# A change to a kernel

A Trainium2 kernel in raw Bass. Each change is traced through the code before it is run; then its result is given, and at the end why.

## The inputs

From the reference program:

~~~python
D_MODEL = 1024
BATCH = 1
SEQ = 1024
DEPTH = 1
N_META = 16
D_CONV = D_MODEL
CONV_WIDTH = 31
HG_HEADS = 8
HG_DK = 128
HG_DV = D_MODEL // HG_HEADS
D_HK = HG_HEADS * HG_DK
D_HV = HG_HEADS * HG_DV
CHUNK = 64
EPS = 1e-6
SPLIT_SIZES = (D_CONV, D_CONV, D_CONV, D_HK, D_HK, D_HV, D_HV, D_MODEL, D_MODEL)
D_IN = D_CONV * 3 + D_HK * 2 + D_HV * 2 + D_MODEL * 2
_first_inputs = first_inputs
_narrow_inputs = first_inputs
LEFT_CHUNKS = 8
BAND = (LEFT_CHUNKS + 1) * CHUNK
ATT_HEAD_DIM = 64
ATT_HEADS = D_MODEL // 128
ATT_WIDTH = ATT_HEADS * ATT_HEAD_DIM
REL_CLIP = 128
CONV_CH = D_MODEL // 4
CONV_K = 3
SG_WIDTH = D_MODEL // 4
SG_GROUPS = 4
SG_GROUP_DIM = SG_WIDTH // SG_GROUPS
SG_BLOCK = 128
GROUP_DIM = 64
MIX_WIDTH = ATT_WIDTH + CONV_CH + SG_WIDTH
N_GROUPS = MIX_WIDTH // GROUP_DIM
IN_WIDTH = 3 * ATT_WIDTH + 3 * CONV_CH + 2 * SG_WIDTH
D_FF = 4 * D_MODEL
_first_inputs_2 = second_inputs
_narrow_inputs_2 = second_inputs
D_MIX = D_MODEL
OFF_Q = 0
def setup_inputs(seed=0):
    out = dict(first_inputs(seed))
    for name, value in second_inputs(seed + 1).items():
        if name != "x":
            out[name + "_2"] = value
    for name, value in third_inputs(seed + 2).items():
        if name != "x":
            out[name + "_3"] = value
    return out
def setup_inputs(seed=0):
    import zlib
    import numpy as np
    out = dict(_drawn_inputs(seed))
    spreads = {}
    factors = {'rel_bias_2': 2.765}
    for name, (base, spread) in spreads.items():
        noise = np.random.default_rng([zlib.crc32(name.encode()), seed]).standard_normal(out[name].shape)
        drawn = base * np.exp(spread * noise) if base else spread * noise
        out[name] = __import__('jax').numpy.asarray(drawn.astype(out[name].dtype))
    for name, factor in factors.items():
        out[name] = (out[name] * factor).astype(out[name].dtype)
    return out
~~~

## The kernel

This version passes the check below. Parts that the changes do not touch are left out, as marked.

~~~python
from contextlib import ExitStack
import numpy as np
import concourse.bass as bass
from concourse import mybir
F = mybir.dt.float32
FR = mybir.dt.float32r
I32 = mybir.dt.int32
ACT = mybir.ActivationFunctionType
ALU = mybir.AluOpType
AX = mybir.AxisListType.X
ADD, SUB, MUL, MAX, MIN = ALU.add, ALU.subtract, ALU.mult, ALU.max, ALU.min
COPY, SQUARE, EXP, SQRT = ACT.Copy, ACT.Square, ACT.Exp, ACT.Sqrt
# ... lines 13 to 41 left out
                  ("selB4", 512), ("tri", 128), ("tril_neg", 128),
                  ("inv", 16)):
    CONSTS[_name] = (_n, _w)
    _n += _w
NCONST = _n
HGRN, GATE, CONV, GATE_C, REC, CNV, OUT1 = 0, 24, 32, 64, 72, 80, 88
SGU, QKV, SHORT, OUT2, MLP2 = 100, 108, 120, 126, 138
GATES3, POOL3, OUT3, MLP3 = 144, 165, 169, 181
NSLAB = 194
def twice(a, b):
    return 2 * list(range(a, b))
FIRST_UPS = ((0, 0, 0), (1, 1, 0), (2, 2, 0), (3, 3, 0), (2, 2, 1), (3, 3, 1), (4, 1, 1), (5, 0, 1))
HELD = (2, 3)
WEIGHTS = [*range(92), *twice(92, 96), *twice(96, 100), *range(100, 122), *twice(122, 126), *range(126, 130), 127, 126,
           *twice(130, 134), *range(134, 155), *twice(155, 159), *range(159, 163), 160, 159, 163, *twice(164, 167)]
# ... lines 57 to 62 stand in the diff
PAIRS = 14
NUP = 7 * PAIRS
DOWN_PAIRS = {MLP2: PAIRS + 2, MLP3: PAIRS}
NDOWN = {base: 7 * n for base, n in DOWN_PAIRS.items()}
UP_ORDER = (1, 3, 2, 7, 6, 5, 4)
UPS = ((0, 1), (1, 1), (0, 2), (1, 2), (0, 3), (0, 7), (0, 6), (0, 5), (0, 4), (1, 3), (1, 7), (1, 6), (1, 5), (1, 4),
       *((j, p) for j in range(2, PAIRS) for p in UP_ORDER))
UP_AT = {up: n for n, up in enumerate(UPS)}
UP_ALONE = {1: (0, 0), 2: (0, 1), 4: (1, 1)}
UP_SUM = {5: ((1, 0), ADD, (1, 1)), 6: (5, SUB, (0, 0)), 3: ((0, 1), SUB, 6), 7: ((0, 0), SUB, (1, 0))}
# ... lines 73 to 79 stand in the diff
IN_ALONE = {2: (0, 0), 5: (1, 1)}
IN_SUM = {1: ((0, 0), ADD, (1, 1)), 3: ((0, 1), SUB, (1, 1)), 4: ((1, 0), SUB, (0, 0)), 6: ((0, 0), ADD, (0, 1)),
          7: ((1, 0), ADD, (1, 1))}
FOLDS = {1: (((0, 0), ADD), ((1, 1), ADD)), 2: (((1, 0), ADD), ((1, 1), SUB)), 3: (((0, 1), ADD), ((1, 1), ADD)),
         4: (((0, 0), ADD), ((1, 0), ADD)), 5: (((0, 0), SUB), ((0, 1), ADD)), 6: (((1, 1), ADD),),
         7: (((0, 0), ADD),)}
TAKEN = {2: "11", 6: "u1", 5: "u3", 7: "u2", 3: "12", 4: "21"}
FIRST_FOLD = {(0, 0): 4, (1, 0): 4, (1, 1): 2, (0, 1): 5}
def fast_product(base, n):
    return UPS[n][1] if n < NUP else DOWN_ORDER[(n - NUP) // DOWN_PAIRS[base]]
def products(base, ps):
    return [n for n in range(NUP, NUP + NDOWN[base]) if fast_product(base, n) in ps]
SUMMED = {base: products(base, W_SUM) for base in DOWN_PAIRS}
# ... lines 93 to 99 stand in the diff
DOWN_REST = tuple((e, k) for e in range(2) for k in range(4))
DOWN_FIRST = ((0, 0), (0, 1), (0, 2), (1, 0), (1, 1), (1, 2), (0, 3), (1, 3))
class Signal:
    def __init__(self, sem, at, draft):
        self.sem, self.at, self.draft, self.n = sem, at, draft, 0
    def tick(self, *key, by=1):
        self.n += by
        assert not self.draft or key not in self.at, key
        self.at[key] = self.n
        return self.sem, by
    def __call__(self, *key):
        return self.sem, (self.at.get(key, 1) if self.draft else self.at[key])
class Transfers:
    def __init__(self, signals):
        self.signals, self.n = signals, 0
# ... lines 115 to 120 left out
class Signals:
    def __init__(self, new):
        self.weight_in = [new("weight_in0"), new("weight_in1")]
# ... lines 124 to 148 left out
        self.fast, self.post, self.copied = new("fast_products"), new("fast_dve"), new("fast_copied")
# ... lines 150 to 185 left out
def pause(n):
    for _ in range(n):
        yield
# ... lines 189 to 203 left out
def program(nc, A, tables, draft):
# ... lines 205 to 210 left out
    raw = sb("raw", [P, 2, KT * 128])
# ... lines 212 to 302 left out
    with ExitStack() as s:
        hx = sb("hx", [P, 2, 3, 4, 512], FR, s)
        wsum = sb("wsum", [P, 4, 512], F, s)
        rawx = sb("rawx", [P, 2, KT * 128], F, s)
# ... lines 307 to 339 left out
    def spent(i):
        return c.gemm(i, 1 if i in DOWN or i - MLP2 in HELD or i - MLP3 in HELD else 0)
# ... lines 342 to 378 left out
    acct, Rt = (eight_of(hx_f[:, z, 2, :, :])[:, 0:T] for z in range(2))
    M0, M1 = META + 512, TM
    def places(a, b, x):
        return {1: (a[:, 0:4, META:M0], b[:, 0:4, META:M0]), 2: (a[:, 4:8, META:M0], b[:, 4:8, META:M0]),
                3: (a[:, 4:8, M0:M1], b[:, 4:8, M0:M1]), 4: (a[:, 0:4, M0:M1], b[:, 0:4, M0:M1]),
                7: (x[:, 0, 0, :, :], x[:, 1, 0, :, :]), 6: (x[:, 0, 1, :, :], x[:, 1, 1, :, :]),
                5: (x[:, 0, 2, :, :], x[:, 1, 2, :, :])}
    IN, PLAIN = places(hh, hl, hx), places(hh_f, hl_f, hx_f)
    which = {MLP2: 0, MLP3: 1}
    BANKS = {MLP2: (4, 5, 6, 7, 0, 1, 2, 3), MLP3: (0, 1, 2, 3, 4, 5, 6, 7)}
    def two(pair, z):
        return pair[z // 4][:, z % 4, :]
    def up_bank(base, n):
        return psum[:, BANKS[base][(n + 2) % 8], :]
# ... lines 393 to 404 stand in the diff
    CACHES = {MLP2: {(1, 1): (PLAIN[1], PLAIN[2]), (0, 0): (PLAIN[5], PLAIN[4])},
              MLP3: {(1, 1): (PLAIN[7], PLAIN[4]), (0, 0): (PLAIN[2], PLAIN[5])}}
    def cache(base, mk, t):
        a, b = CACHES[base][mk]
        return two(a, t) if t < 8 else two(b, t - 8)
# ... lines 410 to 416 stand in the diff
        return wsum[:, list(UP_SUM).index(p), :]
    def w_src(base, n):
        p = fast_product(base, n)
        if n < NUP:
            return w_block(base, n, UP_ALONE[p]) if p in UP_ALONE else up_sum(p)
        return wsum[:, SUMMED[base].index(n) % 4, :] if p in W_SUM else w_block(base, n, W_ALONE[p])
    RAW_AT, SLOT_AT = {MLP2: 7, MLP3: 3}, {MLP2: 3, MLP3: 1}
    def act_raw(base, m):
        return two(PLAIN[RAW_AT[base]], m % 8)
    def act_other(base, m):
        return two(PLAIN[6], LATE[base].index(m) % 8)
    def act_slot(base, z, m):
        return IN[SLOT_AT[base]][z][:, m % 4, :]
    def ups_past(base, p):
# ... lines 431 to 433 left out
    def six_entry(m, hf):
        q = ENTER[hf].index(m)
        return q, side_of(ub[:, 0, :], hf) if q == 0 else six_square(7 * hf + q - 1)
    def six_normed(k):
        return psum[:, BANKS[MLP2][2 + k % 2], :]
# ... lines 439 to 449 left out
    def product_done(base, n):
        pi, t = divmod(n - NUP, DOWN_PAIRS[base])
        if n >= NUP and t == DOWN_PAIRS[base] - 1:
            return c.fast("bank", base, pi, 3)
        return c.fast(base, n)
    def up_free(base, n):
        j, p = UPS[n]
        return c.post(TAKEN[p], base, j) if p in TAKEN else c.copied(base, n)
    def fold_done(base, pi, j):
        return c.post("fold", base, pi, j, len(FOLDS[DOWN_ORDER[pi]]) - 1)
    def slab_behind(i):
        return next((m for m in (MLP2, MLP3) if i in (m + 6, m + 7)), None)
    def acc_of(st):
        return {"n5": acc5, "v1": acc7, "n6": ub[:, 0, :]}.get(st, acct)
# ... lines 464 to 484 left out
    first_row = flat(psum[:, 5:8, :])[:, 512 - META:]
    KEEP_X = (6, 7, 4, 5, 0, 1, 2, 3)
    MIX_ORDER = (0, 1, 2, 3, 4, 6, 7, 5)
    CAT_ORDER = (0, 1, 2, 6, 7, 5, 3, 4)
    POOLS = (3, 2, 1, 0)
    def mixed(k):
        return c.at_act("mx", k) if k < 4 else c.gn_dve("y", k - 4, 1)
    def tensor():
        pe = nc.tensor
        side = Side()
        def grab(ring, key, until):
            x, old = ring.take(key, until)
            if old:
                pe.wait_ge(*old)
# ... lines 499 to 505 stand in the diff
            if 1 in only and (i, kw // 4) not in split_in:
                split_in.add((i, kw // 4))
                pe.wait_ge(*c.lo(i, kw // 4))
            a, b = wh[:, s, kw * 128:(kw + 1) * 128], wl[:, s, kw * 128:(kw + 1) * 128]
            if hd is not None:
                parts = [(pr[:, j, 0:REST], HEAD + j * REST, REST) for j in range(2)]
                lead = [(hd[:, 0:HEAD], 0, HEAD)]
                groups = [parts, lead] if first else [parts + lead]
            else:
                groups = [[(pr[:, j, :], off + j * 512, 512) for j in halves]]
            for z, g in enumerate(groups):
                if z and lead_free:
                    pe.wait_ge(*lead_free)
                for n, (w, x) in enumerate(((a, xh), (b, xh), (a, xl))):
# ... lines 520 to 548 left out
        def gemm_half(i, hf, until, ver=None, e=0):
# ... lines 550 to 636 left out
        def hgrn(h):
# ... lines 638 to 645 left out
            def level(lv, left, right):
                pe.wait_ge(*c.hg_dve("right", h, lv))
                for g in range(2):
                    x = grab(aux, ("A", h, lv, g), c.hg_dve("A", h, lv, g))
# ... lines 650 to 654 left out
                    ins.then_inc(*c.hg_pe.tick("A", h, lv, g))
# ... lines 656 to 668 left out
            def output(g):
                x = grab(aux, ("o", h, g), c.hg_act("o", h, g))
                pe.wait_ge(*c.hg_dve("A", h, LAST, g))
# ... lines 672 to 824 left out
        for hf in range(2):
# ... lines 826 to 873 left out
        def attention(j):
# ... lines 875 to 881 left out
            for n in range(10):
# ... lines 883 to 913 left out
                for hd in range(2):
                    if n >= 2:
# ... lines 916 to 918 left out
                        if hd == 0:
                            if n < 8:
                                pe.wait_ge(*c.at_dve("max", j, n, 1))
                            elif m:
                                pe.wait_ge(*c.at_dve("o", j, m - 1))
                        elif nk > 384:
# ... lines 925 to 938 left out
        for hf in range(2):
# ... lines 940 to 963 left out
            gemm_halves(i, [c.ev("cg", m, 0), c.ev("cg", m)])
            if m == 0:
                gemm_halves(i + 1, [c.ev_v("xh", m, 0), c.ev_v("xh", m)])
                gemm_halves(i + 2, [c.ev("bg", m, 0), c.ev("bg", m)])
                side.finish(job)
                side.add(tile_norm(0))
            else:
                pairs.only(psum[:, 0:2, :], psum[:, 2:4, :])
                pairs.freed = [c.at_act("mx", 3), c.ev("cg", 1)]
                gemm(i + 1, c.ev_v("xh", m))
                gemm(i + 2, c.ev("bg", m), last=True)
        side.drain()
        side.add(pause(1))
        side.add(tile_norm(1))
# ... lines 978 to 984 stand in the diff
                a = hf * 512 + n * 128
                ins = pe.matmul(x[:, n:n + 1], acc_of(st)[:, a:a + 128], ones[:, 0:1], start=True, stop=True)
            ins.then_inc(*c.tok.tick(st, hf))
            yield from pause(2)
            x = grab(aux, ("row", st, hf), c.nrm("ff2" if st == "n5" else "fin2", 7, hf))
            pe.wait_ge(*c.inv(st, hf))
            half_spread(st, hf, 0, x)
        for m in (2, 3):
            gemm(OUT2 + m, c.ev_v("x2", m))
        for hf in range(2):
            for m in range(4, 8):
                gemm_half(OUT2 + 4 * hf + m, hf, c.ev_v("x2", m, hf))
            side.drain()
            side.add(rest_square("n5", hf))
# ... lines 999 to 1003 left out
        def six_sums():
            x = down_bank(MLP2, 5, 0)
            pe.wait_ge(*fold_done(MLP2, 5, 0))
            pe.wait_ge(*c.acc_v("n6", ENTER[0][-1], 0))
# ... lines 1008 to 1010 left out
        def six_rows():
            pe.wait_ge(*fold_done(MLP2, 5, 1))
            pe.wait_ge(*c.inv("n6", 0))
            half_spread("n6", 0, 0, down_bank(MLP2, 5, 1))
        def fast_mlp(base):
            for n in range(NUP):
# ... lines 1017 to 1021 left out
                elif n == 2:
                    for point in pairs.freed:
                        pe.wait_ge(*point)
                elif n >= 8:
# ... lines 1026 to 1030 left out
                for w, y in ((a, xh), (a, xl), (b, xh)):
                    if w is b:
                        pe.wait_ge(*c.w_lo(base, n))
                    for k in range(4):
                        ins = pe.matmul(x, w[:, k * 128:(k + 1) * 128], y[:, k, :], start=(w is a and y is xh and k == 0),
                                        stop=(w is b and k == 3))
                ins.then_inc(*c.fast.tick(base, n))
            D = DOWN_PAIRS[base]
            for pi in range(7):
                for t in range(D):
                    n, m = NUP + D * pi + t, D * pi + t
                    if (base, pi, t) == (MLP2, 6, 4):
                        six_sums()
                    elif (base, pi, t) == (MLP2, 6, 7):
# ... lines 1045 to 1048 left out
                    for w, y in ((a, xh), (a, xl), (b, xh)):
                        if w is b:
                            pe.wait_ge(*c.w_lo(base, n))
                        for j in range(4):
                            if t == 0 and w is a and y is xh:
# ... lines 1054 to 1058 left out
                            ins = pe.matmul(down_bank(base, pi, j), w[:, j * 128:(j + 1) * 128], y,
                                            start=(t == 0 and w is a and y is xh), stop=(t == D - 1 and w is b))
                            if t == D - 1 and w is b:
# ... lines 1062 to 1066 left out
            pairs.freed = ([c.nrm("fin2", 7, 0), c.ev("fin2", 7)] if base == MLP2 else
# ... lines 1068 to 1097 left out
        first_ups(MLP2, "ff2")
        fast_mlp(MLP2)
        side.add(rest_square("n6", 1))
        for hf in range(2):
            for n in range(4):
                until = (c.ev("gates", hf), c.ev("pre", 0, 0, hf), c.ev("pre", 0, 1, hf), c.ev("v3", 0, hf))[n]
                gemm_half(GATES3 + 4 * hf + n, hf, until, "nx3" if n == 0 else None)
# ... lines 1105 to 1252 left out
        for hf in range(2):
# ... lines 1254 to 1271 left out
        last_downs(MLP3, 1)
        half_sums("v2", 1, grab(pairs, ("tok", "v2", 1), c.inv("v2", 1, "var"))[:, 0, :])
        x = grab(pairs, ("row", "v2", 1), c.nrm("v2", 5, 1))
        y = grab(pairs, ("row for gpsimd",), c.row("v2", 1))
        pe.wait_ge(*c.inv("v2", 1, "mean"))
        half_spread("v2", 1, 0, x[:, 0, :])
        pe.wait_ge(*c.inv("v2", 1))
        half_spread("v2", 1, 1, x[:, 1, :])
        half_spread("for gpsimd", 1, 0, y[:, 0, :])
        half_spread("for gpsimd", 1, 1, y[:, 1, :])
    def scalar():
        se = nc.scalar
        side = Side()
        done = [0]
        def split(n):
# ... lines 1287 to 1293 stand in the diff
                    for q in range(NUP + NDOWN[m] - 4, NUP + NDOWN[m]):
                        if w_slot(m, q) // 2 == s:
                            se.wait_ge(*product_done(m, q))
                elif i >= 2:
                    se.wait_ge(*spent(i - 2))
                se.activation(wh[:, s, :], raw[:, s, :], COPY).then_inc(*c.hi.tick(i))
        def slab(i):
            split(i + 1)
            side.turn(KT)
        def duo(i):
            split(i + 1)
            for e, n in duo_steps():
                if n == KT - 1:
                    split(i + e + 2)
                side.turn()
        def last_slab(i, ver, tiles, order=tuple(range(KT))):
            split(i + 1)
            for k in order[:-1]:
                side.turn()
                if k in tiles:
                    high(ver, k, *tiles[k])
# ... lines 1315 to 1320 left out
        def roots(st, slot, func, meta=False, **kw):
# ... lines 1322 to 1371 left out
        def hgrn(h):
# ... lines 1373 to 1399 left out
            se.wait_ge(*c.hg_pe("A", h, 2, 1))
# ... lines 1401 to 1407 left out
            se.wait_ge(*c.hg_pe("A", h, 3, 1))
# ... lines 1409 to 1478 left out
        def conv_norm():
# ... lines 1480 to 1486 left out
            for k in range(8):
# ... lines 1488 to 1491 left out
                elif k == 2:
                    se.wait_ge(*c.cv_dve("o", 7))
                elif k > 3:
# ... lines 1495 to 1539 left out
        for m in range(8):
# ... lines 1541 to 1550 left out
            elif m < 4:
                se.wait_ge(*c.stored("gc", m - 1))
            elif m < 6:
# ... lines 1554 to 1610 left out
        for m, tiles in ((5, (0, 1)), (6, (2, 3, 4)), (7, (5, 6))):
            split(OUT1 + m + 5)
            squares_out(m - 1, 1)
            for k in tiles:
# ... lines 1615 to 1693 left out
        for n, tiles in enumerate(((), (0, 1), (2, 3, 4), (5, 6, 7))):
            if n:
                split(SGU + n + 1)
            for k in tiles:
# ... lines 1698 to 1785 left out
        def w_high(base, n):
# ... lines 1787 to 1789 left out
            elif n < NUP or p in W_SUM:
                se.wait_ge(*c.w_sum(base, n))
            else:
                se.wait_ge(*c.block("cache", base, W_ALONE[p], (n - NUP) % DOWN_PAIRS[base]))
# ... lines 1794 to 1798 left out
        def first_ups(base, high, offset=None):
            early, late = (((0, 4), (1,), (2,), (6,)), (0, 4, 1, 2, 6)) if offset else (((),) * 4, ())
            for q, tiles in enumerate(((), (0, 1), (2, 3, 4), (5, 6, 7))):
                if q in (1, 2):
                    split(base + q + 1)
                for k in tiles:
# ... lines 1805 to 1808 left out
            for k in late:
                offset(k, 1)
            in_highs(base, 7)
            for q in range(4, 8):
                if q < 6:
                    se.wait_ge(*c.gemm(base + FIRST_UPS[q][0], 1))
                    split(base + q)
                if q == 7:
                    w_high(base, 0)
                    w_high(base, 1)
                relu_half(base, q)
                if q < 6:
                    in_highs(base, (6, 5)[q - 4])
        def act_high(base, m):
            se.wait_ge(*(c.a_sum(base, m) if m in LATE[base] else c.act(base, m)))
# ... lines 1824 to 1833 stand in the diff
                if k == 4:
                    for p in IN_ALONE:
                        se.wait_ge(*c.kept(MLP2, p, PAIRS - 2))
                if k < 4:
                    se.wait_ge(*c.post("fold", MLP2, 4, k, 0))
# ... lines 1839 to 1845 stand in the diff
                se.wait_ge(*c.acc_v("n6", ENTER[z][b + 1], z))
            se.activation(dst, side_of(X[:, k, :], hf), SQUARE).then_inc(*c.sq.tick("n6", k, hf))
        def six_high(k):
            x = six_normed(k)
            se.wait_ge(*c.nrm("fin2", k, 0))
            se.activation(side_of(X[:, k, :], 0), x, COPY).then_inc(*c.ev.tick("fin2", k))
            se.activation(hh[:, k, META:META + 512], x, COPY).then_inc(*c.h_hi.tick("nx3", k, 0))
        def six_turn(m):
            six_squares(m)
            t = m - 6 * DOWN_PAIRS[MLP2]
            if t == 7:
                se.wait_ge(*c.tok("n6", 0))
                se.activation(rr[:, 0, 0:4], down_bank(MLP2, 5, 0)[:, 0:4], SQRT, scale=1.0 / 1024,
                              bias=EPS).then_inc(*c.root.tick("n6", 0))
            elif 11 <= t < 15:
                six_high(2 * (t - 11))
                six_high(2 * (t - 11) + 1)
        def copy_out(base, n):
            j, p = UPS[n]
            se.wait_ge(*c.fast(base, n))
            if j > 1:
                se.wait_ge(*c.post(7, base, j - 2))
            elif j == 1:
# ... lines 1869 to 1878 left out
            se.wait_ge(*c.act("first", base, k, hf))
            se.activation(side_of(hdh[:, k, :], hf), PLAIN[4][hf][:, k, :], COPY).then_inc(*c.a_hi.tick("first", base, k, hf))
        def fast_mlp(base):
            for n in range(NUP + NDOWN[base]):
                if n > 1:
                    w_high(base, n)
                m = n - NUP
                if 4 <= n < NUP + 4 and UPS[n - 4][1] == 1:
                    copy_out(base, n - 4)
                if n == 4:
                    in_highs(base, 4)
                if m >= 0:
                    act_high(base, m)
                if base == MLP2:
# ... lines 1893 to 1899 stand in the diff
        split(OUT2 + 4)
        square("n5", 2, c.ev_v("x2", 2))
        split(OUT2 + 5)
        square("n5", 3, c.ev_v("x2", 3))
        for m in (5, 6, 7):
            split(OUT2 + m + 1)
            square("n5", m - 1, c.ev_v("x2", m - 1, 0), 0)
        square("n5", 7, c.ev_v("x2", 7, 0), 0)
        split(OUT2 + 9)
        half_mean_root("n5", 0)
        for m, tiles in ((5, (0, 1)), (6, (2, 3, 4)), (7, (5, 6))):
            split(OUT2 + m + 5)
            square("n5", m - 1, c.ev_v("x2", m - 1, 1), 1)
            for k in tiles:
                mlp_high(k, 0)
        square("n5", 7, c.ev_v("x2", 7, 1), 1)
        split(MLP2 + 1)
        mlp_high(7, 0)
        half_mean_root("n5", 1)
        first_ups(MLP2, mlp_high)
# ... lines 1920 to 1926 stand in the diff
            i = GATES3 + 4 * hf + n
            se.wait_ge(*c.gemm(i, 0))
            x = pairs.of(i, 0)[:, hf, :]
            if n == 0:
                se.activation(side_of(i_, hf), x[0:4, :], COPY)
                se.activation(side_of(f_, hf), x[32:36, :], COPY).then_inc(*c.ev.tick("gates", hf))
            elif n < 3:
                se.activation(pre[:, n - 1, 3 + 512 * hf:515 + 512 * hf], x, COPY).then_inc(*c.ev.tick("pre", 0, n - 1, hf))
            else:
                se.activation(v3[:, 0, 4 * hf:4 * hf + 4, 0:128], chunks(x, 4), COPY).then_inc(*c.ev.tick("v3", 0, hf))
        for n, tiles in enumerate(((), (0, 1), (2, 3, 4), (5, 6, 7))):
            if n:
                split(GATES3 + n + 1)
            for k in tiles:
# ... lines 1941 to 1975 left out
        def head_inputs(h, n):
# ... lines 1977 to 1983 left out
            elif n == 2:
# ... lines 1985 to 1995 left out
        for n in range(4):
            split(GATES3 + 4 + n + 1)
            if n == 1:
                gates_exps()
            elif n == 2:
# ... lines 2001 to 2130 left out
    def vector():
# ... lines 2132 to 2144 left out
        def inverse(st, slot, meta=False):
# ... lines 2146 to 2183 left out
        def hgrn_gate(h):
# ... lines 2185 to 2190 left out
            elif h >= 2:
# ... lines 2192 to 2215 left out
        def hgrn(h):
# ... lines 2217 to 2220 left out
            def keep(lv):
                m = masks[:, lv:lv + 1, :].to_broadcast([P, 4, 128])
                for g in range(2):
                    dst, src = chunks(Ab[:, g * 512:(g + 1) * 512], 4), chunks(aux.of("A", h, lv, g), 4)
                    ve.wait_ge(*c.hg_pe("A", h, lv, g))
                    if lv == 0:
                        if h == 0:
                            ve.wait_ge(*c.small("Ab"))
                        ve.tensor_copy(dst[0:64, :, 64:128], src[0:64, :, 64:128]).then_inc(*c.hg_dve.tick("A", h, lv, g))
                    else:
                        ve.wait_ge(*c.hg_dve("A", h, lv - 1, g))
                        ve.copy_predicated(dst, m.bitcast(I32), src).then_inc(*c.hg_dve.tick("A", h, lv, g))
# ... lines 2233 to 2472 left out
        for m, tiles in ((4, (0, 1, 2)), (5, (3, 4, 5)), (6, (6, 7)), (7, ())):
# ... lines 2474 to 2476 left out
            for k in tiles:
# ... lines 2478 to 2547 left out
        def attention(j):
            yield
            yield
            for n in range(10):
                if n < 8:
                    nk = keys(n)[0]
                    for hd in range(2):
# ... lines 2555 to 2560 left out
                        elif j:
# ... lines 2562 to 2670 left out
        def mlp_norm(k, hf):
            x = side_of(X[:, k, :], hf)
            ve.wait_ge(*(c.stored("xm2", k) if k < 4 else c.stored("xm2", k, hf)))
            ve.wait_ge(*c.bc("n5", hf, 0))
            ve.scalar_tensor_tensor(x, x, V("mlp_g2", k), aux.of("row", "n5", hf), MUL,
# ... lines 2676 to 2681 left out
        add_mean_square("n5", 1)
        mixed_in(3)
        add_mean_square("n5", 2)
        mixed_in(4, 0)
        add_mean_square("n5", 3)
        for m in (5, 6, 7):
            mixed_in(m, 0)
            add_mean_square("n5", m - 1, 0)
        add_mean_square("n5", 7, 0)
        mean_stats("n5", 0)
        for m, tiles in ((4, (0, 1, 2)), (5, (3, 4, 5)), (6, (6, 7)), (7, ())):
            mixed_in(m, 1)
            if m > 4:
                add_mean_square("n5", m - 1, 1)
            for k in tiles:
# ... lines 2697 to 2699 left out
        add_mean_square("n5", 7, 1)
        mlp_low(7, 0)
        mean_stats("n5", 1)
# ... lines 2703 to 2724 left out
        def up_weights(base, j, p):
# ... lines 2726 to 2732 left out
            for mk in (a, b):
                if mk in UP_SUM:
                    ve.wait_ge(*c.w_sum(base, UP_AT[j, mk]))
                xs.append(up_sum(mk) if mk in UP_SUM else w_block(base, n, mk))
            ve.tensor_tensor(up_sum(p), *xs, op).then_inc(*c.w_sum.tick(base, n))
        def w_add(base, n):
# ... lines 2739 to 2742 left out
            for mk in (a, b):
                ve.wait_ge(*(c.block("cache", base, mk, (n - NUP) % DOWN_PAIRS[base]) if mk[0] == mk[1] else c.block("one", base, n)))
# ... lines 2745 to 2750 left out
        def act_sum(base, m):
# ... lines 2752 to 2756 left out
            ve.tensor_tensor(x, x, act_other(base, m), IN_SUM[DOWN_ORDER[m // DOWN_PAIRS[base]]][1]).then_inc(*c.a_sum.tick(base, m))
        def six_add(k, hf):
            q, x = six_entry(k, hf)
            acc = side_of(ub[:, 0, :], hf)
            ve.wait_ge(*c.sq("n6", k, hf))
            if q > 1:
                ve.wait_ge(*c.acc_v("n6", ENTER[hf][q - 1], hf))
            ve.tensor_tensor(acc, acc, x, ADD).then_inc(*c.acc_v.tick("n6", k, hf))
        def six_norm(k):
# ... lines 2766 to 2768 left out
            else:
                ve.wait_ge(*fold_done(MLP2, 5, 2 + k))
            ve.scalar_tensor_tensor(six_normed(k), side_of(X[:, k, :], 0), V("fin_g2", k), down_bank(MLP2, 5, 1), MUL,
                                    MUL).then_inc(*c.nrm.tick("fin2", k, 0))
        def six_low(k):
            ve.wait_ge(*c.h_hi("nx3", k, 0))
            ve.tensor_tensor(hl[:, k, META:META + 512], six_normed(k), fp(hh[:, k, META:META + 512]),
                             SUB).then_inc(*c.h_lo_v.tick("nx3", k, 0))
        def six_turn(m):
            a, t = divmod(m, DOWN_PAIRS[MLP2])
            if a == 5 and t in (4, 5, 6, 8, 10, 12, 14):
                six_add({4: 5, 5: 6, 6: 7, 8: 0, 10: 1, 12: 2, 14: 3}[t], 0)
            elif a == 6:
                if t == 5:
                    mean_stats("n6", 0)
                elif 7 <= t < 12:
                    if t > 7:
                        six_low(2 * (t - 8))
                        six_low(2 * (t - 8) + 1)
# ... lines 2788 to 2795 stand in the diff
            ve.tensor_tensor(side_of(hdl[:, k, :], hf), PLAIN[4][hf][:, k, :], fp(side_of(hdh[:, k, :], hf)),
                             SUB).then_inc(*c.a_lo.tick("first", base, k, hf))
        def row_done(base, j, m):
            x = cbuf(j)[:, m, :]
            ve.scalar_tensor_tensor(x, x, 0.0, x, MAX, MUL).then_inc(*c.post.tick(("row 0", "row 1")[m], base, j))
            ve.wait_ge(*c.post(("row 0", "row 1")[m], base, j))
        def sum_of(base, j, q):
            a, op, b = IN_SUM[q]
            if j == 0 and q == 6 and base == MLP3:
                for k in range(KT):
                    ve.wait_ge(*c.stored("xm3", k))
            if j > 1:
                ve.wait_ge(*c.kept(base, q, j - 2))
            ve.tensor_tensor(hid_sum(j, q), hid_block(j, a), hid_block(j, b), op).then_inc(*c.post.tick(q, base, j))
        def hidden_sums(base, j, step):
            for q in {0: (6, 1), 1: (3,), 2: (4,), 3: (7,)}.get(step, ()):
                sum_of(base, j, q)
        def last_hidden(base, m):
# ... lines 2814 to 2816 left out
            elif m == 0:
                row_done(base, j, 1)
            elif m > 0:
                sum_of(base, j, (4, 7, 1, 3, 6)[m - 1])
        def hidden(base, n):
# ... lines 2822 to 2824 left out
            def add(out, a, b, key):
                ve.tensor_tensor(out, a, b, ADD).then_inc(*c.post.tick(key, base, j))
                ve.wait_ge(*c.post(key, base, j))
# ... lines 2828 to 2830 left out
            if p == 2:
# ... lines 2832 to 2834 left out
                elif j and base == MLP3:
# ... lines 2836 to 2838 left out
            elif p == 6:
                add(h[1, 0], h[1, 0], at[6], "u1")
            elif p == 5:
# ... lines 2842 to 2853 left out
        def fold(base, pi, j):
            p = DOWN_ORDER[pi]
# ... lines 2856 to 2858 left out
            for z, (mt, op) in enumerate(FOLDS[p]):
# ... lines 2860 to 2866 left out
                ins.then_inc(*c.post.tick("fold", base, pi, j, z))
        def fast_mlp(base):
# ... lines 2869 to 2882 left out
            D = DOWN_PAIRS[base]
            for n in range(NUP + NDOWN[base]):
# ... lines 2885 to 2890 left out
                if m < 0:
                    if 9 <= n < 14:
                        hidden_sums(base, 0, n - 9)
                    elif n >= 14:
                        hidden_sums(base, n // 7 - 1, n % 7)
                    hidden(base, n)
                act_sum(base, m + 5)
                if m >= -3 and m + 3 < NDOWN[base]:
                    act_low(base, m + 3)
                if -2 <= m < 6:
                    last_hidden(base, m)
                if m >= D and t in (1, 3, 5, 7):
                    fold(base, m // D - 1, t // 2)
                if base == MLP2:
                    six_turn(m)
                elif 0 <= m - 5 * PAIRS - 5 < 8:
                    first_low(base, m - 5 * PAIRS - 5)
# ... lines 2908 to 2915 stand in the diff
            for m in range(2 * HALVED[base]):
                i, e = down_at(base, m // 2), m % 2
                ve.wait_ge(*c.gemm(i, e))
                ve.tensor_tensor(X[:, m, :], X[:, m, :], flat(pairs.of(i, e)), ADD).then_inc(*c.ev_v.tick("dn", base, 7, m))
        def block_norm(k, hf):
            x = side_of(X[:, k, :], hf)
            ve.wait_ge(*c.bc("n6", hf, 0))
            ve.scalar_tensor_tensor(x, x, V("fin_g2", k), aux.of("row", "n6", hf), MUL,
                                    MUL).then_inc(*c.nrm.tick("fin2", k, hf))
        def block_low(k, hf):
            half_low("nx3", k, hf, side_of(X[:, k, :], hf))
        fast_mlp(MLP2)
        mean_stats("n6", 1)
        for k in range(KT):
# ... lines 2930 to 3126 left out
        def add_up(st, m, hf, first):
# ... lines 3128 to 3130 left out
            elif m > first:
# ... lines 3132 to 3318 left out
        half_stats("v2", 1)
        times(6, 0)
        minus(7, 0)
        times(7, 0)
        for k in range(6):
            minus(k, 1)
            if k > 1:
                times(k - 2, 1)
        times(4, 1)
        times(5, 1)
    def gpsimd():
        gp = nc.gpsimd
        side = Side()
        done = [0]
        def split(n):
# ... lines 3334 to 3340 stand in the diff
                    gp.tensor_tensor(wl[:, s, a], raw[:, s, a], fp(wh[:, s, a]), SUB).then_inc(*c.lo.tick(i, p))
        def slab(i):
            split(i + 1)
            side.turn(KT)
        def duo(i):
            split(i + 1)
            for e, n in duo_steps():
                if n == KT - 1:
                    split(i + e + 2)
                side.turn()
        def fast_mlp(base):
            split(base + 5)
            for n in range(NUP + NDOWN[base]):
                gp.wait_ge(*c.w_hi(base, n))
                gp.tensor_tensor(w_ring(wl, base, n), w_src(base, n), fp(w_ring(wh, base, n)), SUB).then_inc(*c.w_lo.tick(base, n))
# ... lines 3356 to 3381 left out
        def hgrn(h):
            ahead = h + 1 if h < 7 else None
            yield from pause(4)
            gp.wait_ge(*c.hg_pe("A", h, 0, 1))
            below(h, 4)
            yield from pause(2)
            gp.wait_ge(*c.hg_pe("A", h, 1, 1))
            below(h, LAST)
            yield from pause(9)
            if ahead:
                gp.wait_ge(*c.hg_dve("scan", ahead))
                gp.wait_ge(*c.hg_pe("A", h, 4, 1))
# ... lines 3394 to 3462 left out
        fast_mlp(MLP2)
        half_lows("nx3", GATES3 - 4, lambda k, hf: side_of(X[:, k, :], hf), (1,))
# ... lines 3465 to 3496 left out
        split(i + 6)
        first_values(1)
        for m in (4, 5, 6):
            add_value(m, 1)
        last_norm(6)
        last_norm(7)
    def sync():
        sp = nc.sync
        side = Side()
        done = [0]
        def fetch(n):
            while done[0] <= min(n, NSLAB - 1):
                i = done[0]
                done[0] += 1
# ... lines 3511 to 3521 stand in the diff
                sp.wait_ge(*before)
            sp.dma_start(out, in_).then_inc(*s.tick(*key, by=16))
        def block(key, out, in_):
            s, before = c.blocks.turn()
            if before:
                sp.wait_ge(*before)
            sp.dma_start(out, in_).then_inc(*s.tick(*key, by=16))
        def act(key, out, in_):
            s, before = c.acts.turn()
            if before:
                sp.wait_ge(*before)
            sp.dma_start(out, in_).then_inc(*s.tick(*key, by=16))
        def keep_hidden(key, out, in_):
            s, before = c.keeps.turn()
            if before:
                sp.wait_ge(*before)
# ... lines 3538 to 3544 stand in the diff
                    sp.wait_ge(*c.w_lo(base, UP_AT[j - 2, 4]))
                elif z == 0:
                    sp.wait_ge(*c.tok("n5" if base == MLP2 else "v1", 1))
                block(("up", base, j, z), (rawx, raw)[j % 2][:, s, :], A["wup"][which[base], 2 * j + z])
        def keep_block(base, j, p):
            sp.wait_ge(*c.post({2: "row 0", 5: "row 1"}.get(p, p), base, j))
            keep_hidden((base, p, j), HD[which[base], p - 1, j], hid_block(j, IN_ALONE[p]) if p in IN_ALONE else hid_sum(j, p))
        def keep_pair(base, j):
            for p in (2, 5, 6, 1, 3, 4, 7):
                keep_block(base, j, p)
        def down_step(base, m):
            pi, t = divmod(m, DOWN_PAIRS[base])
            n, p = NUP + m, DOWN_ORDER[pi]
            if p == 4:
                sp.wait_ge(*(ups_past(base, 1 if t < 8 else 2) if base == MLP2 else ups_past(base, 7 if t < 8 else 4)))
                block(("cache", base, (1, 1), t), cache(base, (1, 1), t), A["wdn"][which[base], 2 * t + 1, :, 512:1024])
            elif p == 1:
                sp.wait_ge(*c.fast(base, NUP - 1))
                block(("cache", base, (0, 0), t), cache(base, (0, 0), t), A["wdn"][which[base], 2 * t, :, 0:512])
            elif p != 3:
# ... lines 3565 to 3567 left out
                block(("one", base, n), stream(base, r), A["wdn"][which[base], a, :, b:b + 512])
# ... lines 3569 to 3590 left out
        def fast_mlp(base, name):
            up_pair(base, 0)
            fetch(base + 5)
            for q in range(8):
                i, u, hf = FIRST_UPS[q]
                sp.wait_ge(*c.ev("squared", base, u, hf))
                store(("ht", base, u, hf), side_of(HT[which[base], u], hf), up_half(q))
                if q == 3 and base == MLP3:
                    for k in (3, 5, 7, 0, 4, 1, 2, 6):
                        sp.wait_ge(*c.ev("v1", k, 1))
                        store(("xm3", k), XS[k], X[:, k, :])
                if q in (5, 6):
                    up_pair(base, 1, (q - 5,))
            for j in range(PAIRS - 1):
                if j + 2 < PAIRS:
                    up_pair(base, j + 2)
# ... lines 3607 to 3621 stand in the diff
                    load(("xl", base, k, hf), side_of(X[:, k, :], hf), side_of(XS[k], hf))
                if base == MLP3 and 0 <= m - 5 * PAIRS < 8:
                    first_in(base, m - 5 * PAIRS)
        def store(key, out, in_):
            s, before = c.stores.turn()
            if before:
                sp.wait_ge(*before)
            sp.dma_start(out, in_).then_inc(*s.tick(*key, by=16))
        def slab(i, last=False):
            fetch(i + 2)
            side.turn(KT - 1)
            if last:
                fetch(i + 3)
            side.turn()
        def duo(i):
# ... lines 3637 to 3641 left out
        for k in range(KT):
            load(("x", k), X0[:, k, :], A["xin"][k])
        load(("vec",), vec[:, :], A["vec"])
        load(("cst",), cst[:, 0:256], A["cst"][:, 0:256])
        fetch(1)
        load(("cst", "rest"), cst[:, 256:], A["cst"][:, 256:])
        sp.wait_ge(*c.h_lo_v("in", 6))
        sp.wait_ge(*c.h_lo_p("in", 7))
        load(("masks",), flat(masks[:, :, :]), A["masks"])
# ... lines 3651 to 3698 left out
        load(("xr", 0), xr_of(0), A["xin"][0][:, META:TM])
        duo(OUT1)
        for m in range(1, 4):
            sp.wait_ge(*(c.ev_v("out", m - 2) if m > 1 else c.ev_v("mrg", 7)))
            load(("xr", m), xr_of(m), A["xin"][m][:, META:TM])
        fetch(OUT1 + 5)
        tiles = [(m, hf) for hf in range(2) for m in range(4, 8)]
        for n, (m, hf) in enumerate(tiles):
            fetch(OUT1 + 6 + n)
            sp.wait_ge(*(c.ev_v("out", *tiles[n - 4]) if n > 3 else c.ev_v("out", 2 + n // 2)))
            load(("xr", m, hf), xr_of(m, hf), A["xin"][m][:, META + 512 * hf:META + 512 * hf + 512])
# ... lines 3710 to 3716 left out
        def biases(j):
            for hd in range(2):
                if j:
                    sp.wait_ge(*c.at_dve("max", j - 1, 7, hd))
                load(("bias", 2 * j + hd), bias[:, hd, :], A["bias"][2 * j + hd])
# ... lines 3722 to 3724 left out
        load(("sgw",), flat(sgw[:, :, :]), A["sgw"])
        load(("sgc",), flat(sgc[:, :, :]), A["sgc"])
# ... lines 3727 to 3755 left out
        fast_mlp(MLP2, "xm2")
        fetch(GATES3 + 4)
        for n in range(4):
            fetch(GATES3 + 5 + n)
# ... lines 3760 to 3763 left out
        load(("w_pool",), flat(wp[:, :, :]), A["w_pool"])
        for i in range(GATES3 + 8, POOL3 + 4):
# ... lines 3766 to 3775 left out
        for hf in range(2):
            for k in range(KT):
                sp.wait_ge(*c.ev("v2", k, hf))
                store(("out", k, hf), side_of(A["out"][k], hf), side_of(X[:, k, :], hf))
# ... lines 3780 to 3786 left out
def slabs(I):
    def cut(w, cols):
        return [w[:, c:c + 128].reshape(8, 128, 128).transpose(1, 0, 2).reshape(128, 1024) for c in cols]
    def mlp(up, down):
        d = down[0:512].reshape(4, 128, 4, 2, 128).transpose(2, 1, 3, 0, 4) if down is not None else ()
# ... lines 3792 to 3887 left out
def layout(I):
# ... lines 3889 to 3899 left out
    return {
# ... lines 3901 to 3905 left out
        "wts": np.stack(slabs(I)),
# ... lines 3907 to 3912 left out
_INS = ("xin", "wts", "wup", "wdn", "vec", "cst", "masks", "bias", "sgw", "sgc", "w_pool")
def kernel(**inputs):
# ... lines 3915 to 3919 left out
    for draft in (True, False):
        nc = bacc.Bacc("TRN2", target_bir_lowering=False, num_devices=1)
        A = {n: nc.dram_tensor("in_" + n, arrays["in_" + n].shape, F, kind="ExternalInput").ap() for n in _INS}
        A["out"] = nc.dram_tensor("out_y", [KT, P, T], F, kind="ExternalOutput").ap()
        program(nc, A, tables, draft)
# ... lines 3925 to 3927 left out
~~~

## The check

Each version is built for the chip and then run in the instruction-level simulator with its race detector on. The run must end, and the outputs must be finite and agree with the reference within bounds. A version can fail by a data race, a semaphore race, a deadlock, NaN or inf, wrong values, a read of memory that it has not written, or a refusal by the build. The simulator fills memory that was never written with NaN and refuses most reads of bytes that still belong to an earlier tile.

## Change 1, to the kernel above

~~~diff
--- before.py
+++ after.py
@@ -57,6 +57,8 @@
 HALVED = {MLP3: 1}
 def down_at(base, j, hf=0):
     return base + 6 + j + hf * (4 - HALVED[base])
+def place(i):
+    return (i + (i >= GATES3)) % 2
 def heads_at(h, n):
     return GATES3 + (8 if h == 0 else 5 + 4 * h + n)
 DOWN = {down_at(MLP3, j) for j in range(4)} | {down_at(MLP3, j, 1) for j in range(HALVED[MLP3], 4)}
@@ -73,7 +75,7 @@
 UP_IN = {7: ((1, 1), SUB, (0, 1)), 6: (7, ADD, (0, 0)), 5: ((0, 1), SUB, (0, 0)), 4: ((1, 0), SUB, 6)}
 SUM_TURN = {**{5: (1, (5,)), 6: (1, (6, 3)), 7: (1, (7,))},
             **{7 * j + z: (j + 1, ps) for j in range(1, PAIRS - 1) for z, ps in ((3, (5,)), (4, (6, 3)), (5, (7,)))}}
-DOWN_ORDER = (4, 7, 2, 1, 5, 3, 6)
+DOWN_ORDER = (4, 7, 2, 1, 5, 6, 3)
 W_ALONE = {3: (0, 0), 4: (1, 1)}
 W_SUM = {1: ((0, 0), ADD, (1, 1)), 2: ((1, 0), ADD, (1, 1)), 5: ((0, 0), ADD, (0, 1)), 6: ((1, 0), SUB, (0, 0)),
          7: ((0, 1), SUB, (1, 1))}
@@ -93,7 +95,7 @@
 STREAMED = {base: products(base, (5, 6, 2, 7)) for base in DOWN_PAIRS}
 LATE = {base: [m for m in range(NDOWN[base]) if m % DOWN_PAIRS[base] >= PAIRS and DOWN_ORDER[m // DOWN_PAIRS[base]] in IN_SUM]
         for base in DOWN_PAIRS}
-ENTER = ((4, 5, 6, 7, 0, 1, 2, 3), (0, 1, 2, 3, 4, 5, 6, 7))
+ENTER = ((4, 5, 6, 7, 0, 1, 2, 3), (0, 4, 1, 5, 2, 6, 3, 7))
 BEFORE = {"rec": CONV + 39, "cnv": REC + 7, "mrg": CNV + 7, "mix": SHORT + 5, "cat": POOL3 + 3}
 GP_TILES = (3, 5, 7)
 POOL_ORDER = (0, 1, 2, 6, 7, 3, 4, 5)
@@ -393,12 +395,12 @@
     def down_bank(base, pi, j):
         return psum[:, BANKS[base][j if pi % 2 else 4 + j], :]
     def w_slot(base, n):
-        return (n + 2 * (base % 2)) % 4
+        return (n + 2 * place(base)) % 4
     def w_ring(ring, base, n):
         z = w_slot(base, n)
         return ring[:, z // 2, z % 2 * 512:z % 2 * 512 + 512]
     def raw_slot(base, r):
-        return (r + 2 * (base % 2)) % 8
+        return (r + 2 * place(base)) % 8
     def stream(base, r):
         z = raw_slot(base, r)
         return (raw, rawx)[z // 4][:, z // 2 % 2, z % 2 * 512:z % 2 * 512 + 512]
@@ -410,7 +412,7 @@
     def w_block(base, n, mk):
         if n < NUP:
             j = UPS[n][0]
-            return (rawx, raw)[j % 2][:, (mk[0] + base) % 2, 512 * mk[1]:512 * mk[1] + 512]
+            return (rawx, raw)[j % 2][:, (mk[0] + place(base)) % 2, 512 * mk[1]:512 * mk[1] + 512]
         t = (n - NUP) % DOWN_PAIRS[base]
         return cache(base, mk, t) if mk[0] == mk[1] else stream(base, STREAMED[base].index(n))
     def up_sum(p):
@@ -499,7 +501,7 @@
             return x
         split_in = set()
         def three(pr, hd, i, k, kw, first, final, xh, xl, off, halves=(0, 1), lead_free=None, only=(0, 1, 2)):
-            s = i % 2
+            s = place(i)
             if 1 not in only and i not in split_in:
                 split_in.add(i)
                 pe.wait_ge(*c.hi(i))
@@ -978,7 +980,7 @@
         duo(OUT2, "mix", [c.ev_v("x2", 0), c.ev_v("x2", 1)], order=MIX_ORDER)
         side.drain()
         def rest_square(st, hf):
-            yield from pause(4)
+            yield from pause(4 if st == "n5" else 16)
             x = grab(aux, ("tok", st, hf), c.root(st, hf))
             pe.wait_ge(*c.acc_v(st, 7, hf))
             for n in range(4):
@@ -1287,7 +1289,7 @@
             while done[0] <= min(n, NSLAB - 1):
                 i = done[0]
                 done[0] += 1
-                s = i % 2
+                s = place(i)
                 se.wait_ge(*c.weight_in[s](i))
                 if slab_behind(i):
                     m = slab_behind(i)
@@ -1824,10 +1826,9 @@
             se.wait_ge(*(product_done(base, NUP + m - 4) if m > 3 else ups_past(base, SLOT_AT[base])))
             se.activation(act_slot(base, 0, m), act_raw(base, m), COPY).then_inc(*c.a_hi.tick(base, m))
         def six_squares(m):
-            for a, hf, tiles in ((5, 0, {3: 4, 4: 5, 5: 6, 6: 7, 7: 0, 9: 1, 11: 2, 13: 3}), (6, 1, {6: 0, 8: 1, 10: 2, 13: 3})):
-                k = tiles.get(m - a * DOWN_PAIRS[MLP2])
-                if k is not None:
-                    six_square_of(k, hf)
+            k = {3: 4, 4: 5, 5: 6, 6: 7, 7: 0, 9: 1, 11: 2, 13: 3}.get(m - 5 * DOWN_PAIRS[MLP2])
+            if k is not None:
+                six_square_of(k, 0)
         def six_square_of(k, hf):
             q, dst = six_entry(k, hf)
             if hf == 0:
@@ -1839,7 +1840,7 @@
                 else:
                     se.wait_ge(*c.post("fold", MLP2, 2, k - 4, 0))
             else:
-                se.wait_ge(*(c.post("fold", MLP2, 5, k, 0) if k < 4 else c.post("fold", MLP2, 6, k - 4, 0)))
+                se.wait_ge(*(c.post("fold", MLP2, 6, k % 4, k // 4)))
             r = 7 * hf + q - 1
             if q and r > 3:
                 z, b = divmod(r - 4, 7)
@@ -1893,7 +1894,9 @@
                     six_turn(m)
                 elif 0 <= m - 5 * PAIRS - 4 < 8:
                     first_high(base, m - 5 * PAIRS - 4)
-            split(base + 7)
+            split(base + 6)
+            if base == MLP3:
+                split(base + 7)
         split(OUT2 + 3)
         for m in (0, 1):
             square("n5", m, c.ev_v("x2", m))
@@ -1920,7 +1923,10 @@
         def in_high(k, hf):
             half_high("nx3", k, hf, side_of(X[:, k, :], hf), c.nrm("fin2", k, hf))
         fast_mlp(MLP2)
-        for k in range(4, 8):
+        six_square_of(0, 1)
+        six_square_of(4, 1)
+        split(GATES3 + 1)
+        for k in ENTER[1][2:]:
             six_square_of(k, 1)
         half_mean_root("n6", 1)
         def first_inputs(n, hf):
@@ -2788,8 +2794,6 @@
                     if t < 11:
                         six_norm(2 * (t - 7))
                         six_norm(2 * (t - 7) + 1)
-                elif t > 12:
-                    six_add(t - 12, 1)
         def first_low(base, q):
             k, hf = q // 2, q % 2
             ve.wait_ge(*c.a_hi("first", base, k, hf))
@@ -2908,8 +2912,10 @@
             for j in range(4):
                 fold(base, 6, j)
                 if base == MLP2 and j:
-                    six_add(3 + j, 1)
+                    for k in ENTER[1][max(1, 2 * j - 2):2 * j]:
+                        six_add(k, 1)
             if base == MLP2:
+                six_add(3, 1)
                 six_add(7, 1)
             ve.wait_ge(*fold_done(base, 6, 3))
         def whole_groups(base):
@@ -3334,7 +3340,7 @@
             while done[0] <= min(n, NSLAB - 1):
                 i = done[0]
                 done[0] += 1
-                s = i % 2
+                s = place(i)
                 gp.wait_ge(*c.hi(i))
                 for p in range(2):
                     a = slice(p * 512, (p + 1) * 512)
@@ -3511,11 +3517,11 @@
                 if slab_behind(i):
                     m = slab_behind(i)
                     for r in range(len(STREAMED[m]) - 8, len(STREAMED[m])):
-                        if raw_slot(m, r) // 2 == i % 2:
+                        if raw_slot(m, r) // 2 == place(i):
                             sp.wait_ge(*c.w_sum(m, STREAMED[m][r]))
                 elif i >= 2:
                     sp.wait_ge(*c.lo(i - 2, 1))
-                sp.dma_start(raw[:, i % 2, :], A["wts"][WEIGHTS[i]]).then_inc(*c.weight_in[i % 2].tick(i, by=16))
+                sp.dma_start(raw[:, place(i), :], A["wts"][WEIGHTS[i]]).then_inc(*c.weight_in[place(i)].tick(i, by=16))
         def load(key, out, in_):
             s, before = c.loads.turn()
             if before:
@@ -3538,7 +3544,7 @@
             sp.dma_start(out, in_).then_inc(*s.tick(*key, by=16))
         def up_pair(base, j, zs=(0, 1)):
             for z in zs:
-                s = (z + base) % 2
+                s = (z + place(base)) % 2
                 if j == 1:
                     sp.wait_ge(*c.lo(base + 4 + z, 1))
                 elif j:
@@ -3607,15 +3613,16 @@
                 keep_pair(base, j)
             last = {5: (2,), 6: (5,), 7: (4,), 8: (7,), 9: (1,), 10: (3,), 11: (6,)}
             back = [(4 * a + b, 0) for b in range(4) for a in range(2)] + [(k, 1) for k in (4, 5, 6, 7, 0, 1, 2, 3)]
+            first_back = DOWN_PAIRS[base] - (2 if base == MLP3 else 1)
             for m in range(NDOWN[base]):
                 down_step(base, m)
                 for p in last.get(m, ()):
                     keep_block(base, PAIRS - 1, p)
-                if m == 12:
+                if m == first_back:
                     for j in (PAIRS - 2, PAIRS - 1):
                         for p in range(1, 8):
                             sp.wait_ge(*c.kept(base, p, j))
-                if m >= 12 and back:
+                if m >= first_back and back:
                     k, hf = back.pop(0)
                     for key in [(name, k)] if k < 4 or base == MLP3 else [(name, k, z) for z in range(2)]:
                         sp.wait_ge(*c.stored(*key))
~~~

### Trace

1. The hunks in order.
- `place(i)` is new: slab parity that shifts by one from `GATES3` on.
- `DOWN_ORDER` swaps its last two products: 6 at pi 5, 3 at pi 6.
- `ENTER[1]` becomes (0,4,1,5,2,6,3,7).
- `w_slot`, `raw_slot`, `w_block`, `three`, both `split`s, `fetch` and `up_pair` use `place`: slots of `raw`, `rawx`, `wh`, `wl`, and `weight_in[0/1]`.
- `rest_square` pauses 16 turns for "n6".
- `six_squares` loses the hf 1 tiles, and `six_square_of` changes its hf 1 wait.
- Scalar `fast_mlp` ends with `split(base + 6)`, plus `base + 7` for MLP3. After MLP2 come squares 0 and 4, `split(GATES3 + 1)`, then the other six squares.
- Vector `six_turn` loses its hf 1 adds; the tail of its `fast_mlp` gains them.
- Sync's `back` loads start at 15 for MLP2 and 12 for MLP3.

2. Parity. place(143)=143%2=1 and place(144)=145%2=1, place(145)=0, place(146)=1. The i to i-2 pairing breaks only at 144 and 145. Those are MLP2+6 and MLP2+7, which `slab_behind` catches, so they do not use the i-2 branch. 146 waits on `c.lo(144,1)`, and both have slot 1. Closed.

3. Can slab 144 overwrite live weights? NUP=98 and NDOWN[MLP2]=112, so the last products are 206 to 209. place(138)=0, so w_slot gives 2,3,0,1. Slot 1 is freed by 206 and 207, slot 0 by 208 and 209. The scalar loop tests `w_slot(m, q) // 2 == s`: 144 waits on 206 and 207, and 145 on 208 and 209. The last of these is mapped to `c.fast("bank", base, 6, 3)`. `wl` is written by GpSimd only after `c.hi(i)`. Closed.

4. MLP3: place(181)=0, place(185)=0, place(187)=0. Products 192 and 193 use slots 0,1, the half that slab 187 takes. `up_pair` at j=1, z=0 has s=0 and waits on `lo(185,1)`, slot 0; z=1 has s=1 and slab 186, place 1. All parities flip together. Closed.

5. Raw ring. STREAMED[MLP2] has 64 entries; r=56 to 63 give raw slots 0 to 7. Slots 2 and 3 (r=58,59) are `raw[:,1]`, and `raw_slot // 2 == place(144)` selects them. All these products lie in W_SUM, so `w_sum` ticks exist. `weight_in[place(i)]` is ticked by sync, and scalar waits on `weight_in[s]` with the same function. Closed.

6. Does the swapped order break operands? Products 6 and 3 need block (0,0), loaded at p=1 (pi 3) into PLAIN[5] and PLAIN[4] for MLP2. `six_high` writes `hh[:, k, META:META+512]` in pi 6, which is PLAIN[1]/PLAIN[2], the (1,1) cache. That cache serves 4, 7, 2 and 1, all by pi 3. No live cache is hit. LATE keeps the same ten m values, since 6 and 3 are both in IN_SUM.

7. Folds. FOLDS[6] has one entry, FOLDS[3] two. `fold_done` takes `len(FOLDS[...]) - 1`, so pi 5 waits on z=0 and pi 6 on z=1. Quadrant (0,1) gets 5 and 3; (1,1) gets 2, 1, 6 and 3. Both now finish at pi 6: (0,1) with z=0, (1,1) with z=1. The new wait `c.post("fold", MLP2, 6, k % 4, k // 4)` gives z=0 for k<4 and z=1 for k≥4. Correct. Half 0 still ends at pi 4 for k<4 and pi 2 for the rest, as its waits say.

8. The sum of squares. Scalar order is 0,4,1,5,2,6,3,7. Vector slices `ENTER[1][max(1, 2*j-2):2*j]`: j=1 gives 4; j=2 gives 1,5; j=3 gives 2,6; then 3 and 7. Every `acc_v` key is ticked once, in ENTER order. `c.acc_v("n6", 7, 1)` is still the last. Adding 4 waits only on `sq(4,1)`, and needs square 0 in `ub` as well; scalar issued it first, and the Trainium skill (PSUM) states that ScalarE's queue is strict FIFO.

9. Cycle between them? Square q=5 (k=6) has r=11, r-4=7, z=1, b=0, so it waits on `acc_v(4,1)`; q=6 waits for 1, q=7 for 5. Those adds need only earlier squares. q=1 waits on `acc_v(0,0)`, ticked in pi 5. Fold (6,1) needs only the tensor engine. `split(145)` needs product 209 and a DMA that depends on earlier `w_sum`s. No cycle. The place of `six_square` is left out; its ring wait has distance four, as before.

10. Sync. At MLP2 m=15 it waits on the `kept` keys, the last of which is stored at m=11 after `post(6)`, made by vector at m=5. `back` loads (0,0) at 15, (4,0) at 16, (1,0) at 17, (5,0) at 18, up to (7,0) at 22. Vector folds pi 0 at m=17,19,21,23. Sync steps 16 to 22 use the first stream entries r=0 to 6, within the eight slots, so they do not need w_sums later than fold 0. The waits for activation slots are left out; the printed lines show no return edge to the folds. The (k,1) loads end at m=30, before their first fold at pi 2. Closed for the printed part.

11. The pause. After MLP2 the tensor engine adds `rest_square("n6", 1)` and runs four `gemm_half` calls on slabs 144 to 147. Scalar meets `half_mean_root("n6", 1)` before `split(GATES3 + n + 1)` with n=1, so hi(146) and `ev("gates", 0)` come after the root. By the printed form in `six_turn`, a root waits for `tok`. Must `tok` therefore be issued before the third `gemm_half` needs slab 146? Yes. With eight turns per call, sixteen are spent by the first two calls, and the generator's 17th turn issues the ones-matmuls. That falls at the head of the third call. Whether the turn comes before or after that call's `hi` wait and pair grab is in the left-out body of `gemm_half`. A turn after them would hang: the tensor engine would wait on scalar and scalar on `tok`.

12. That edge is a possible deadlock, not a shown one. If turns precede the waits, or more turns run per call, it closes. Sixteen is exactly the edge, and the later wait on `acc_v(7,1)` itself depends on no later gemm.

13. Weighing. Slots, cache, fold indices and add order all close on printed lines. The riskiest new access is slab 144 in slot 1 while MLP2 finishes, closed by `if w_slot(m, q) // 2 == s`. The only open danger is the 16-turn pause against hi(146), which would hang. The forecast is a pass, with deadlock as the alternative.

Verdict before the run: it passes the check (chance of passing: 66 in 100).

### Result

The version deadlocked.

~~~text
DeadlockException: Deadlock detected!
simulate(): machine quiescent with 32 timeline(s) still parked — deadlock:
  core 0 I-13492: parked on SemWait { wait: SyncWait { sync_type: semaphore, id: 117, ant_name: Some("evacuated_act"), wait_mode: sem_ge_imm, wait_value: Some(173), wait_reg: None }, receive_overhead_ns: 12 }
  core 0 I-21967: parked on SemWait { wait: SyncWait { sync_type: semaphore, id: 122, ant_name: Some("token_sums"), wait_mode: sem_ge_imm, wait_value: Some(9), wait_reg: None }, receive_overhead_ns: 8 }
  core 0 I-27601: parked on SemWait { wait: SyncWait { sync_type: semaphore, id: 123, ant_name: Some("token_roots"), wait_mode: sem_ge_imm, wait_value: Some(11), wait_reg: None }, receive_overhead_ns: 7 }
[cut]
~~~

## Trying a fix

Step 11 found it: `pause(16)` overruns. Scalar is parked on `token_sums` 9, vector on `token_roots` 11; the wait on `evacuated_act` 173 is likely the tensor engine's pair grab. The message is cut. `tok` must precede that grab, so the pause must shrink.

~~~diff
--- before.py
+++ after.py
@@ -981,5 +981,5 @@
         side.drain()
         def rest_square(st, hf):
-            yield from pause(4 if st == "n5" else 16)
+            yield from pause(4 if st == "n5" else 6)
             x = grab(aux, ("tok", st, hf), c.root(st, hf))
             pe.wait_ge(*c.acc_v(st, 7, hf))
~~~

With six pauses the sums are issued on turn seven, within the first two `gemm_half` calls even at four turns each, before a third call can need `gates` evacuated. The row spread follows two turns later, likely before the fourth call. The squares need no later gemm. The remaining risk is a fault behind this one, in the moved `back` loads, the swapped products or the left-out lines, since the run stopped before MLP3. Chance of passing: 76 in 100.

The patched version passed the check.

The run confirms that six pauses issue the token sums early enough, and that nothing behind them fails; it was not run on a chip. The patch cures the fault. It gives up ten of the twelve turns of delay that the change added, and keeps the rest of the change. Four or eight turns per call, and the third call's grab, were guesses at the left-out body of `gemm_half`. The run settles neither.

## Why change 1 failed

The rule comes from the code: a semaphore wait passes only if its increment is issued without needing that wait. Before the change, `pause(4)` issued the token sums at the fifth turn, likely in the first call, before the main line needed a bank pair that scalar releases after its root.

A chip would hang too (not run): the same waits are in the program, and the Trainium skill (Debugging Trainium Hangs) names unsatisfiable semaphore waits as a cause of hangs.

The trace in hindsight. Step 11 reached the right place, counted to the 17th turn and named the pair grab, but steps 12 and 13 set it aside: "That edge is a possible deadlock, not a shown one." The forecast assumed without reason that a turn comes before the third call's waits.

Printed lines already weighed the other way. A product needs its banks before its first matmul, and `until = (c.ev("gates", hf), ...)[n]` ties the release of the first call's banks to `c.ev("gates", 0)`, which by step 11's own order comes after `half_mean_root("n6", 1)`. At eight turns per call, sixteen pauses leave no margin before the third call.

Step 13 named `hi(146)` alone as the danger; the message shows an evacuation wait instead. Step 12's remark that `acc_v(7,1)` depends on no later gemm is true but does not touch this edge.

To carry over. When a change delays a side job on an in-order engine, count the turns until its increment is issued, and check that no main-line wait before that turn, bank release included, depends on that increment through another engine.
